# A change to a kernel

A Trainium2 kernel in raw Bass for eight cores. Each change is traced through the code before it is run; then its result is given, and at the end why.

## The inputs

From the reference program:

~~~python
D_MODEL = 1024
BATCH = 16
SEQ = 256
DEPTH = 4
DEC_BATCH = 8
DEC_SEQ = 1024
PAST_LEN = 256
GRID_W = 64
A_W = D_MODEL // 2
NA_HEADS = 8
NA_DH = (D_MODEL // 2) // NA_HEADS
NA_W = NA_HEADS * NA_DH
KH_MAX = 8
KW = 16
QB = 16
KB = QB + KW
POOL_W = D_MODEL // 2
POOL_WINDOWS = (2, 4, 8, 16)
N_POOL_GROUPS = 4
POOL_G = POOL_W // N_POOL_GROUPS
MLA_HEADS = 8
NOPE = 64
ROPE = 32
QK_DIM = NOPE + ROPE
V_DIM = 64
Q_LORA = 384
KV_LORA = 256
ROPE_BASE = 10000.0
MLP_HIDDEN = 4 * D_MODEL
N_EVEN = (DEPTH + 1) // 2
N_ODD = DEPTH // 2
Q_BLOCK = 128
DENSE_KEY_LIMIT = 1024
NEG_INF = -1e30
EPS = 1e-6
kernel_name = "hybrid_dit_prefix_ctx_step"
def setup_inputs(seed: int = 0) -> dict:
    key = jax.random.key(seed)
    ks = jax.random.split(key, 32)
    f32 = jnp.float32
    def nrm(k, shape, scale=1.0):
        return jax.random.normal(k, shape, f32) * scale
    def gain(k, shape):
        return 1.0 + 0.1 * jax.random.normal(k, shape, f32)
    D = D_MODEL
    even_in = 3 * A_W + 3 * NA_W
    odd_in = POOL_W + Q_LORA + KV_LORA + ROPE
    return {
        "x_prompt": nrm(ks[0], (BATCH, SEQ, D)),
        "x_sample": nrm(ks[1], (DEC_BATCH, DEC_SEQ, D)),
        "cache_na_k": nrm(ks[2], (DEC_BATCH, N_EVEN, PAST_LEN, NA_HEADS, NA_DH)),
        "cache_na_v": nrm(ks[3], (DEC_BATCH, N_EVEN, PAST_LEN, NA_HEADS, NA_DH)),
        "cache_mla_ckv": nrm(ks[4], (DEC_BATCH, N_ODD, PAST_LEN, KV_LORA)),
        "cache_mla_kpe": nrm(ks[5], (DEC_BATCH, N_ODD, PAST_LEN, ROPE)),
        "c": nrm(ks[6], (DEC_BATCH, D)),
        "c_ctx": nrm(ks[7], (D,)),
        "ada_w": nrm(ks[8], (DEPTH, D, 6 * D), 0.5 * D ** -0.5),
        "ada_b": nrm(ks[9], (DEPTH, 6 * D), 0.02),
        "norm1_g": gain(ks[10], (DEPTH, D)),
        "norm2_g": gain(ks[11], (DEPTH, D)),
        "mlp_w1": nrm(ks[12], (DEPTH, D, MLP_HIDDEN), D ** -0.5),
        "mlp_w2": nrm(ks[13], (DEPTH, MLP_HIDDEN, D), MLP_HIDDEN ** -0.5),
        "even_w_in": nrm(ks[14], (N_EVEN, D, even_in), D ** -0.5),
        "even_conv_w": nrm(ks[15], (N_EVEN, 3, A_W), 3 ** -0.5),
        "na_q_norm": gain(ks[16], (N_EVEN, NA_DH)),
        "na_k_norm": gain(ks[17], (N_EVEN, NA_DH)),
        "na_rpb": nrm(ks[18], (N_EVEN, NA_HEADS, 2 * KH_MAX - 1, 2 * KW - 1), 0.1),
        "even_w_out": nrm(ks[19], (N_EVEN, A_W + NA_W, D), (A_W + NA_W) ** -0.5),
        "odd_w_in": nrm(ks[20], (N_ODD, D, odd_in), D ** -0.5),
        "pool_w": nrm(ks[21], (N_ODD, N_POOL_GROUPS, POOL_G, POOL_G), POOL_G ** -0.5),
        "pool_scale": gain(ks[22], (N_ODD, POOL_W)),
        "q_a_norm": gain(ks[23], (N_ODD, Q_LORA)),
        "w_q_b": nrm(ks[24], (N_ODD, Q_LORA, MLA_HEADS * QK_DIM), Q_LORA ** -0.5),
        "kv_a_norm": gain(ks[25], (N_ODD, KV_LORA)),
        "w_kv_b": nrm(ks[26], (N_ODD, KV_LORA, MLA_HEADS * (NOPE + V_DIM)), KV_LORA ** -0.5),
        "mla_q_norm": gain(ks[27], (N_ODD, QK_DIM)),
        "mla_k_norm": gain(ks[28], (N_ODD, QK_DIM)),
        "odd_w_out": nrm(ks[29], (N_ODD, POOL_W + MLA_HEADS * V_DIM, D), (POOL_W + MLA_HEADS * V_DIM) ** -0.5),
    }
~~~

## The kernel

This version passes the check below. Parts that the changes do not touch are left out, as marked.

~~~python
from contextlib import ExitStack
import numpy as np
import concourse.bass as bass
import concourse.mybir as mybir
from concourse.bass_utils import run_bass_kernel_spmd
F32 = mybir.dt.float32
BF16 = mybir.dt.bfloat16
AF = mybir.ActivationFunctionType
ALU = mybir.AluOpType
AXX = mybir.AxisListType.X
NCORES = 8
D = 1024
# ... lines 13 to 15 left out
COST = dict(pe=0.0, act=0.62, dve=0.72, pool=1.1, sp=0.1)
class Book:
# ... lines 18 to 25 left out
    def done(self, name, *signal):
        self.total[name] = self.total.get(name, 0) + 1
        self.at[signal] = (name, self.total[name])
        self.by[signal] = self.step
        self.cost[self.step] = self.cost.get(self.step, 0.0) + COST[self.step[0]]
        return self.handle(name), 1
    def columns(self, n):
        self.cost[self.step] = self.cost.get(self.step, 0.0) + max(n / 2400.0 + 0.0025, 0.03)
    def landed(self, name, *signal, mb=1.0):
        self.total[name] = self.total.get(name, 0) + 16
        self.at[signal] = (name, self.total[name])
        self.by[signal] = self.step
        self.cost[self.step] = self.cost.get(self.step, 0.0) + (0.55 if self.step[0] == "pool" else 0.1)
        self.load[signal] = mb
        return self.handle(name), 16
    def after(self, engine, *signals):
        need = {}
        for s in signals:
            if s is None or self.counted is None:
                continue
            self.needs.setdefault(self.step, set()).add(s)
            name, v = self.counted[s]
            if v > self.seen.get((engine, name), 0):
                self.seen[engine, name] = need[name] = v
        return [(self.handle(name), v) for name, v in need.items()]
# ... lines 51 to 54 left out
    def take(self, what, *freed):
        slot = min(range(self.n), key=lambda k: self.until[k])
        self.i += 1
        before, self.freed[slot] = self.freed[slot], freed
        self.until[slot] = max([self.over.get(x, 0.0) for x in freed if x] + [0.001 * self.i])
        self.place[what] = slot
        return slot, before
    def of(self, what):
        return self.place[what] if what in self.place else self.placed.get(what, 0)
# ... lines 64 to 67 left out
        before, self.freed[b] = self.freed[b], freed
# ... lines 69 to 71 left out
    def take(self, zone, until, what, *freed):
        return self.hold(min(zone, key=lambda b: self.until[b]), until, what, *freed)
    def of(self, what):
        return self.place[what] if what in self.place else self.placed.get(what, 0)
# ... lines 76 to 94 left out
def later(book, due):
    due = {s: due.get(s, k) for s, k in book.planned.items()}
    for _ in range(60):
# ... lines 98 to 106 left out
def schedule(book, early):
# ... lines 108 to 110 left out
    over, start, clock, queue = {}, {}, dict(pe=0.0, act=0.0, dve=0.0, pool=0.0, sp=0.0), [0.0]
# ... lines 112 to 129 left out
    while any(heads.values()):
# ... lines 131 to 164 left out
GP = Group("P", [0], 4, [(0, 2), (2, 2)])
GS = Group("S", [1, 2], 8, [(0, 8)])
CPK = (("c", 16), ("adab", 192), ("n1g", 32), ("n2g", 32), ("convw", 24), ("gqna", 2), ("gkna", 2), ("pscale", 8),
       ("qag", 6), ("kvag", 4), ("gqn", 2), ("gkn", 2), ("gqr", 64), ("gkr", 64))
CPN = sum(n for _, n in CPK)
# ... lines 170 to 224 left out
def lay(T, span, steps):
    t0, t1 = span
    whole = sum(c for _, c in steps)
# ... lines 228 to 241 left out
def even_heads_S(l, cost_conv):
    steps = []
    for j in range(4):
        slots = [("cx" if n < 2 else "cb", j + 1, n, k) for n in range(3) for k in range(2)] if cost_conv and j < 3 else []
        for hf in range(2):
            for n, u in enumerate(UNITS[hf]):
                steps.append((("h", "S", l, j, hf, n), unit_cost(u)))
                if slots and n % 2 == 1:
                    kind, jj, w, k = slots.pop(0)
# ... lines 251 to 253 left out
def plan():
    T = {}
    st = []
    for G, w, k in ((GP, 0, 0), (GP, 1, 0), (GS, 0, 0), (GS, 1, 0), (GP, 2, 0), (GS, 0, 1), (GS, 1, 1), (GS, 2, 0)):
# ... lines 258 to 264 left out
        for G in (GP, GS):
            for k in range(G.nb):
                st += [(("cx", G.name, 0, j, k, w), MM) for w in range(2)]
        for G in (GP, GS):
# ... lines 269 to 282 left out
    for G, key in ((GP, "aP"), (GS, "aS")):
# ... lines 284 to 295 left out
    for l in (1, 3):
        for G, key in ((GP, "aP"), (GS, "aS")):
            n, S = G.name, G.name == "S"
            st = []
            def kvb(kb, nt):
                return [(("kn", n, l, kb, j), 1.2 if nt == 4 else 0.7) for j in range(4)] + \
# ... lines 302 to 319 left out
        for G, key in ((GP, "mP"), (GS, "mS")):
# ... lines 321 to 337 left out
        for G in (GP, GS):
# ... lines 339 to 370 left out
                        ("cx", g, l, j, nb - 1, 1))
                for jp in range(2):
                    add("WC", ("wb", own, l, jp), ("even_w_in", l // 2, 8 + jp * 3), T["cb", fi, l, 2 * jp, 0, 2],
                        T["cb", g, l, 2 * jp + 1, nb - 1, 2] + 2, ("cb", g, l, 2 * jp + 1, nb - 1, 2))
    free = {"WC": [0.0] * N_WC, "WB": [0.0] * N_WB, "WA": [0.0] * 8}
    held = {k: [None] * len(v) for k, v in free.items()}
    loads, slot = [], {}
    for t0, res, what, src, t1, freed, ncol in sorted(use, key=lambda u: u[0]):
        room = 6 if what[0] == "ada" and res == "WA" and what[2] >= 8 else len(free[res])
        s = min(range(room), key=lambda x: free[res][x])
        due = max(t0 - (30.0 if what[:2] == ("ada", 0) else LEAD), free[res][s] + 0.3)
        loads.append((due, res, s, what, src, held[res][s], ncol))
        slot[what] = (res, s)
        free[res][s], held[res][s] = max(t1, due), freed
    loads.sort(key=lambda x: x[0])
    return loads, slot
ROUNDS, EARLY = 3, 10.0
SZ, BZ, PZ, JZ = 19008, 13056, 4608, 14592
ARENA_W = SZ + PZ
WA_AT = (4096, 5120, 9984, 11008, 12032, 13056, 6144, 7168)
WB_AT = 8960
def build(depth=4):
    return built()[0]
def built(rounds=ROUNDS, early=EARLY):
# ... lines 395 to 401 stand in the diff
            counted, placed, was = book.at, places, due
            due = later(book, base)
            if same and was == due:
                break
        print("round", n, "passes", _ + 1, same)
        if n < rounds:
            base, over = schedule(book, early)
            due = base
            print("scheduled", max(base.values()))
    return nc, book, rings
def program(T, counted, placed, due, over):
    nc = bass.Bass("TRN2", target_bir_lowering=False)
    loads, slot = tiles(T)
    def din(name, shape):
        return nc.dram_tensor(name, list(shape), F32, kind="ExternalInput").ap()
    def dout(name, shape):
        return nc.dram_tensor(name, list(shape), F32, kind="ExternalOutput").ap()
    xin = din("xin", (128, 3, 4096))
    cpk = din("cpk", (128, CPN))
    src = dict(ada_w=din("ada_w", (4, 24, 128, 2048)), mlp_w1=din("mlp_w1", (4, 16, 128, 2048)),
               mlp_w2=din("mlp_w2", (4, 16, 128, 2048)), even_w_in=din("even_w_in", (2, 12, 128, 2048)),
               even_w_out=din("even_w_out", (2, 4, 128, 2048)), odd_w_in=din("odd_w_in", (2, 4, 128, 2048)),
               odd_w_in2=din("odd_w_in2", (2, 128, 1280)), odd_w_out=din("odd_w_out", (2, 4, 128, 2048)))
    rpbx = din("rpbx", (2, 16, 128, 480))
# ... lines 426 to 437 left out
    nak_out = dout("nak_out", (2, 512, 512))
    nav_out = dout("nav_out", (2, 512, 512))
    ckv_out = dout("ckv_out", (2, 256, 512))
    kpe_out = dout("kpe_out", (2, 512, 32))
    with ExitStack() as st:
        book = Book(nc, st, counted, due)
        done, landed, after = book.done, book.landed, book.after
        def sb(name, shape, dt=F32):
            return st.enter_context(nc.sbuf_tensor(name, list(shape), dt))
# ... lines 447 to 460 left out
        RS = sb("RS", (128, 2, 512))
        SQn = sb("SQn", (128, 2, 512), BF16)
        SQ = sb("SQ", (128, 2, 512), BF16)
        NT = sb("NT", (128, 2, 512))
        SM = sb("SM", (128, 4, 8))
        RT = sb("RT", (128, 512))
        RK = sb("RK", (128, 128))
        arena = sb("arena", (128, ARENA_W))
        rings = {}
        def ring(name, n):
            rings[name] = Ring(n, (placed or {}).get(name, {}), over)
            return rings[name]
        banks = rings["banks"] = Banks((placed or {}).get("banks", {}), over)
        rSQn, rSQ, rRN, rRS, rNT, rSM = ring("SQn", 2), ring("SQ", 2), ring("RN", 1), ring("RS", 2), ring("NT", 2), ring("SM", 4)
        def view(lo, shape, dt=F32):
# ... lines 476 to 486 left out
        def slots(lo, n, shape, dt=F32):
            w = 1
            for s in shape[1:]:
                w *= s
            w = w if dt == F32 else (w + 1) // 2
            return [view(lo + k * w, shape, dt) for k in range(n)]
        WSLOT = dict(WC=[WC[:, s, :].rearrange("p (k c) -> p k c", k=8) for s in range(N_WC)],
                     WA=[view(lo, (128, 8, 256), BF16) for lo in WA_AT],
                     WB=slots(WB_AT, N_WB, (128, 8, 256), BF16))
# ... lines 496 to 525 left out
        def mlp_mem(G, l):
            m = Mem()
            lo = 0 if G.name == "S" else SZ
            m.hid = slots(lo, 2, (128, 8, G.n), BF16)
            n = 3 if G.name == "S" else 2
            m.msk = slots(lo + 8 * G.n, n, (128, 512), BF16)
            m.rmsk = ring("msk%s%d" % (G.name, l), n)
            return m
        def values(m, V):
            m.V = V
            m.vpair = lambda vt: V[:, vt * 4:vt * 4 + 4, :].rearrange("p j (s e) -> p j s e", e=64)[:, :, 0:3:2, :]
            m.vo = lambda vt, h: V[:, vt * 4 + h // 2, (h % 2) * 64:(h % 2) * 64 + 128]
        def even_mem(G, l):
            m, n = Mem(), G.name
            S = n == "S"
            lo = 0 if S else SZ
            m.q, m.k, m.aT = slots(lo, 3, (128, 4, G.n), BF16)
            lo = 6 * G.n if S else (JZ if l == 0 else BZ)
            nv = G.nt + (2 if S else 0)
            values(m, view(lo, (128, nv * 4, 192), BF16))
            lo += nv * 384
            m.cg, m.ub = slots(lo, 2, (128, G.n))
            lo += 2 * G.n
            if S:
                m.kc = view(lo, (128, 4, 256), BF16)
# ... lines 551 to 556 stand in the diff
                m.tt, m.rtt = slots(lo + 960, 2, (128, 4, 960), BF16), ring("tt%d" % l, 2)
            m.att = m.q
            return m
        def odd_mem(G, l):
            m, n = Mem(), G.name
            S = n == "S"
            nk = (256 if S else 0) + G.n
            lo = 0 if S else SZ
            m.KT = view(lo, (96, 8, nk), BF16)
            m.QT = view(lo + 4 * nk, (96, 8, G.n), BF16)
            lo += 4 * nk + 4 * G.n
            if not S:
                m.wk = view(lo, (128, 2, 512), BF16)
                lo = BZ
            nv = nk // 128
            values(m, view(lo, (128, nv * 4, 192), BF16))
            lo += nv * 384
            z1 = lo
            if S:
                m.wk = view(lo, (128, 2, 512), BF16)
                lo += 512
            m.wq = view(lo, (128, 3, 768), BF16)
            m.wv = view(lo + 1152, (128, 2, 512), BF16)
            lo += 1664
            m.ck = view(lo, (128, 2, 512), BF16)
            m.ql = view(lo + 512, (128, 3, 512), BF16)
            m.qt, m.rqt = slots(lo + 1280, 2, (128, 8, 96), BF16), ring("qt%s%d" % (n, l), 2)
            m.kp, m.rkp = slots(lo + 2048, 2, (128, 192), BF16), ring("kp%s%d" % (n, l), 2)
            m.sqq, m.rsqq = slots(lo + 2240, 2, (128, 384), BF16), ring("sqq%s%d" % (n, l), 2)
# ... lines 586 to 597 left out
            m.Pr, m.rPr = slots(lo + 1536, k, (128, 1024 if S else 512), BF16), ring("Pr%s%d" % (n, l), k)
# ... lines 599 to 603 left out
        AM = {(G.name, l): (odd_mem if l % 2 else even_mem)(G, l) for G in (GP, GS) for l in range(DEPTH)}
# ... lines 605 to 611 left out
        tms = slots(0, 8, (128, 512))
# ... lines 613 to 642 left out
        def free_V(G, l):
            if l == 0:
                return [("ada", 0, 7)] if G is GS else []
            if G is GS:
                return [("mf", "S", l - 1, 1, 7), ("epv", l, 3, 1)]
            return [("osv", l - 1, 7, 9)]
        def free_conv(G, l):
            return free_V(G, l) if l or G is GP else [("ada", 0, 19)]
# ... lines 651 to 667 left out
        def tensor(pe):
# ... lines 669 to 733 left out
            def out_proj(G, l):
                g, m = G.name, AM[G.name, l]
                lo, hi = (m.pool, m.att) if l % 2 else (m.aT, m.att)
                for k in range(G.nb):
                    for n in range(8):
# ... lines 739 to 745 left out
                        wt, sl = tile("wo", g, l, n // 2), slice(k * 512, (k + 1) * 512)
                        for kc in range(8):
                            i = mm(bank(b), wt[:, kc, n % 2 * 128:n % 2 * 128 + 128], lo[:, kc, sl] if kc < 4 else hi[:, kc - 4, sl], kc == 0, kc == 7)
                        i.then_inc(*done("attention output in PSUM", *lab))
            def qk_groups(G, l):
                for which, k, j in qk_order(G, l):
# ... lines 752 to 760 left out
                    i.then_inc(*done("queries and keys in PSUM", *lab))
# ... lines 762 to 769 left out
            def v_groups(G, l):
                own = "PS" if l == 0 else G.name
                for vt in range(G.nt):
                    yield T["v", G.name, l, vt]
                    lab = ("v", G.name, l, vt)
                    b, before = banks.take(ATT, T["v", G.name, l, vt] + 3.2, lab, ("V",) + lab[1:], ("vo",) + lab[1:] if G.name == "P" else None)
# ... lines 776 to 782 left out
                    i.then_inc(*done("values in PSUM", *lab))
# ... lines 784 to 811 left out
            def even_P_scores(l):
                m = AM["P", l]
                for j in range(4):
                    for s in range(2):
                        yield T["h", "P", l, j, s]
                        lab = (l, j, s)
                        sc, before = pair_banks(j * 2 + s, T["h", "P", l, j, s] + 2.0, ("eps",) + lab, ("epx",) + lab)
                        for w in after("pe", *before, ("qkn", "P", l, 0, 0, j), ("qkc", l, j)):
# ... lines 820 to 824 left out
                        i.then_inc(*done("scores in PSUM", "eps", *lab))
            def even_P_sums(l):
                m = AM["P", l]
                for j in range(4):
                    for s in range(2):
# ... lines 830 to 837 left out
                        for a in range(2):
                            for c in range(2):
                                i = mm(bank(4 + a)[:, s * 256:(s + 1) * 256], m.vo(s * 2 + c, 2 * j + a),
# ... lines 841 to 864 left out
            def even_S_sums(l):
                m = AM["S", l]
                for j in range(4):
                    for hf in range(2):
                        for n, (kind, rg, b) in enumerate(UNITS[hf]):
# ... lines 870 to 880 left out
                            for a in range(2):
                                if kind == "c":
                                    i = mm(bank(4 + a), m.vo(vt, 2 * j + a), p[:, a * 512:(a + 1) * 512], n == 0, False, True)
                                else:
                                    c, r0, r1, u, i0 = rg
                                    av = bank(4 + a).rearrange("p (r x) -> p r x", x=64)
                                    i = mm(av[:, r0 - 8 * hf:r1 - 8 * hf, b * 24:b * 24 + 40], m.vo(vt, 2 * j + a),
                                           p[:, a * 512:a * 512 + (r1 - r0) * 40].rearrange("p (r x) -> p r x", x=40), False, n == 7, True)
                            i.then_inc(*done("attention sums in PSUM", "esv", *lab))
            def latents(G, l):
                g, S = G.name, G.name == "S"
                for k in range(G.nb):
                    hb = blk(G.tbs[k])
                    for kind, n in (("lk", 2), ("lq", 3)):
                        for c in range(n):
                            if kind == "lq" and c == 0:
# ... lines 897 to 906 left out
                                i.then_inc(*done("rotary keys in PSUM", *lab))
# ... lines 908 to 932 left out
            def key_groups(G, l):
                g, m = G.name, AM[G.name, l]
                for kb in ((0, 1, 2) if g == "S" else (0,)):
                    ncol = 256 if g == "S" and kb == 0 else 512
                    nt = ncol // 128
                    for j in range(4):
                        yield T["kn", g, l, kb, j]
                        lab = ("kn", g, l, kb, j)
                        b, before = banks.take(ATT, T["kn", g, l, kb, j] + 2.4, lab, ("knq",) + lab[1:], ("knK", g, l, kb, 2 * j), ("knK", g, l, kb, 2 * j + 1))
# ... lines 942 to 945 left out
                        i.then_inc(*done("keys in PSUM", *lab))
                    for t in range(nt):
# ... lines 948 to 954 left out
                        i.then_inc(*done("values in PSUM", *lab))
            def key_sums(G, l):
                g = G.name
                for kb in ((0, 1, 2) if g == "S" else (0,)):
                    nt = 2 if g == "S" and kb == 0 else 4
                    for j in range(4):
                        yield T["kn", g, l, kb, j] + LAG["ks"]
                        before = ()
                        if j == 0:
                            b, before = banks.take(ATT, T["kn", g, l, kb, 3] + LAG["kr"] + 0.6, ("kst", g, l, kb), ("rk", g, l, kb))
# ... lines 965 to 978 left out
                    i.then_inc(*done("turned keys in PSUM", "kT", g, l, kb))
# ... lines 980 to 1063 left out
            def odd_S_sums(l):
                m = AM["S", l]
                for h in range(8):
                    for c in range(10):
# ... lines 1068 to 1075 left out
                        for u in range(2):
                            i = mm(bank(4 + u), m.vo(c, h), p[:, u * 512:(u + 1) * 512], c == 0, c == 9, True)
# ... lines 1078 to 1090 left out
            def odd_P_sums(l):
                m = AM["P", l]
                for h in range(8):
                    for s in range(2):
# ... lines 1095 to 1101 left out
                        for c in range(2):
                            i = mm(bank(4 + h % 2)[:, s * 256:(s + 1) * 256], m.vo(2 * s + c, h), p[:, c * 256:(c + 1) * 256], c == 0, c == 1, True)
# ... lines 1104 to 1138 left out
        def scalar(act):
# ... lines 1140 to 1144 left out
            def rstd(name, what, npsum, need, inv_n, freed):
                s, before = (rRN if what[0] == "rstd" else rRS).take(what, freed)
                o = RT[:, :] if what[0] == "rstd" else RS[:, s, :]
                for w in after("act", *before, need, ("eps",)):
# ... lines 1149 to 1168 left out
            def norm_shifts(G, l, which, k):
# ... lines 1170 to 1173 left out
                for kc in range(8):
# ... lines 1175 to 1182 left out
                    else:
                        tm = NT[:, rNT.of(("tm",) + N + (kc,)), :]
# ... lines 1185 to 1223 left out
            def v_copies(G, l):
                g, m = G.name, AM[G.name, l]
                for vt in range(G.nt):
                    if G is GS and vt % 2:
                        continue
                    yield T["v", g, l, vt] + (2.75 if G is GP else 1.95)
                    for w in after("act", ("vo", g, l, vt) if G is GP else ("v", g, l, vt), *free_V(G, l)):
                        act.wait_ge(*w)
                    act.activation(out=m.vpair(vt), in_=psum("v", g, l, vt).rearrange("p (j s e) -> p j s e", j=4, s=2), func=AF.Copy).then_inc(
                        *done("values by ACT", "V", g, l, vt))
            def conv_copies(G, l, j):
                g, m, i = G.name, AM[G.name, l], l // 2
                for k in range(G.nb):
                    yield T["cx", g, l, j, k, 0] + MM + 0.2
                    sl = slice(k * 512, (k + 1) * 512)
                    o, x = m.cg[:, sl], psum("cx", g, l, j, k, 0)
                    need = [("aT", g, l, k, j - 1)] if j else free_conv(G, l)
                    for w in after("act", ("cx", g, l, j, k, 0), *need):
                        act.wait_ge(*w)
                    act.activation(out=rows(o) if G is GS else o, in_=grid(x) if G is GS else x, func=AF.Copy).then_inc(
                        *done("conv copies", "cg", g, l, j, k))
                yield T["cx", g, l, j, G.nb - 1, 1] + MM + 1.3
                for w in after("act", *[("ub", g, l, j, k) for k in range(G.nb)]):
                    act.wait_ge(*w)
                act.activation(out=m.cg[:, :], in_=m.ub[:, :], func=AF.Copy, scale=cw[:, i, 1, j:j + 1]).then_inc(*done("conv centre", "cw", g, l, j))
            def even_P_exps(l):
                m = AM["P", l]
                for j in range(4):
                    for s in range(2):
# ... lines 1253 to 1259 stand in the diff
            def tables(l):
                m = AM["S", l]
                for j in range(4):
                    for u in range(4):
                        yield T["h", "S", l, j, 0, 0] - LAG["tab"] + u * 0.7
                        a, b = u // 2, u % 2
                        if u == 0:
                            x, before = m.rtt.take(("tab", l, j), ("esm", l, j, 1, 7))
                            for w in after("act", *before):
                                act.wait_ge(*w)
                        for w in after("act", ("stg", l, j, u)):
                            act.wait_ge(*w)
                        act.activation(out=m.tt[x][:, a * 2, b * 480:b * 480 + 480], in_=m.stg[m.rstg.of(("stg", l, j, u))], func=AF.Exp).then_inc(
                            *done("bias tables", "tab", l, j, u))
            def even_S_exps(l):
                m = AM["S", l]
                for j in range(4):
                    for hf in range(2):
                        for n, (kind, rg, bb) in enumerate(UNITS[hf]):
                            yield T["h", "S", l, j, hf, n] + 0.5
                            lab = (l, j, hf, n)
                            x, before = m.rPr.take(("esx",) + lab, ("esv",) + lab)
                            for w in after("act", *before, ("ess",) + lab):
                                act.wait_ge(*w)
# ... lines 1284 to 1307 left out
            def rotary_key_copies(G, l):
                g, m = G.name, AM[G.name, l]
                for k in range(G.nb):
# ... lines 1311 to 1315 left out
                    act.activation(out=m.kraw[:, v0:v0 + 4, :], in_=psum("kpe", g, l, k)[:, 0:128].rearrange("p (q d) -> p q d", q=4), func=AF.Copy).then_inc(
                        *done("rotary keys", "kraw", g, l, k))
            def key_squares(G, l):
                g, m = G.name, AM[G.name, l]
                for kb in ((0, 1, 2) if G is GS else (0,)):
                    ncol = 256 if G is GS and kb == 0 else 512
                    c0 = vt0(G, kb) * 128
                    for j in range(4):
                        yield T["kn", g, l, kb, j] + 0.7
                        lab = (g, l, kb, j)
                        s, before = rSQ.take(("knq",) + lab, ("kst",) + lab)
                        for w in after("act", *before, ("kn",) + lab):
                            act.wait_ge(*w)
                        x = psum("kn", *lab)
# ... lines 1330 to 1332 left out
                        act.activation(out=m.KT[0:64, 2 * j, c0:c0 + ncol], in_=x[0:64, 0:ncol], func=AF.Copy, scale=gkn_sb[0:64, l // 2:l // 2 + 1]).then_inc(
                            *done("keys by ACT", "knK", g, l, kb, 2 * j))
            def value_copies(G, l):
                g, m = G.name, AM[G.name, l]
                for kb in ((0, 1, 2) if G is GS else (0,)):
                    for t in range(2 if G is GS and kb == 0 else 4):
# ... lines 1339 to 1344 left out
                        act.activation(out=m.vpair(vt), in_=psum("kv", g, l, kb, t).rearrange("p (j s e) -> p j s e", j=4, s=2), func=AF.Copy).then_inc(
                            *done("values by ACT", "V", g, l, vt))
            def key_rstd(G, l):
                g, m = G.name, AM[G.name, l]
                for k, kb in enumerate((0, 1, 2) if G is GS else (0,)):
                    nt, v0 = (2 if G is GS and kb == 0 else 4), vt0(G, kb)
                    yield T["kn", g, l, kb, 0]
# ... lines 1352 to 1356 left out
                    yield T["kn", g, l, kb, 3] + LAG["kr"]
                    f = m.rk[:, v0:v0 + nt, :].rearrange("p t h -> p (t h)")
                    for w in after("act", ("rks", g, l, kb), ("eps",)):
# ... lines 1360 to 1373 left out
            def query_squares(G, l):
                g, m = G.name, AM[G.name, l]
                for tt in range(G.nt):
# ... lines 1377 to 1384 left out
                    for w in after("act", ("qss", g, l, tt, 1), ("eps",)):
# ... lines 1386 to 1450 left out
        def vector(dve):
            def setup():
# ... lines 1453 to 1459 left out
                dve.memset(eps_sb[:], EPS).then_inc(*done("constants", "eps"))
# ... lines 1461 to 1483 left out
            def norm_scales(G, l, which, k):
# ... lines 1485 to 1493 left out
                else:
                    for kc in range(8):
                        yield htime(G, l, which, k, kc)
                        s, before = rNT.take(("tm",) + N + (kc,), ("h",) + N + (kc,))
# ... lines 1498 to 1500 left out
                        dve.scalar_tensor_tensor(out=NT[:, s, :], in0=yT[:, kc, blk(tb)], scalar=A[:, l, kc, G.m:G.m + 1], in1=r,
# ... lines 1502 to 1540 left out
                        yield T["mf", g, l, k, n] + MM + 0.3
                        y_update(G, l, n, tb, psum("mf", g, l, k, n), 40, ("ym", g, l, k, n), 0,
                                 [("mf", g, l, k, n), ("ym", g, l, 2, 3, G.nb - 1, 1)])
            def out_proj(G, l):
                g = G.name
                for k, tb in enumerate(G.tbs):
                    for n in range(8):
                        yield T["o", g, l, k, n] + MM + 0.3
                        last = ("ym", g, l - 1, G.nb - 1, 7) if l else None
                        y_update(G, l, n, tb, psum("o", g, l, k, n), 16, ("yo", g, l, k, n), 0, [("o", g, l, k, n), last, ("mod", l, 11)])
            def head_scales(G, l):
                g, m = G.name, AM[G.name, l]
                for h, k, b, ready, t in heads_of(G, l):
                    yield t + LAG["av"] + 2.6
                    pn = slice(0, 64) if h % 2 == 0 else slice(64, 128)
                    r = RS[pn, rRS.of(("hr", g, l, k, h)), :]
                    need = [] if l % 2 == 0 else [("u", g, l, G.nt - 1)]
                    for w in after("dve", ("hr", g, l, k, h), *need):
                        dve.wait_ge(*w)
                    dve.tensor_tensor(out=m.att[pn, h // 2, k * 512:(k + 1) * 512], in0=bank(b)[pn, :], in1=r, op=ALU.mult).then_inc(
                        *done("attention", "att", g, l, k, h))
            def qk_scales(G, l):
                for which, k, j in qk_order(G, l):
                    g, m, i = G.name, AM[G.name, l], l // 2
                    lab, sl = (g, l, which, k, j), slice(k * 512, (k + 1) * 512)
# ... lines 1566 to 1572 stand in the diff
                        dve.wait_ge(*w)
                    gain = (gqna_sb if which == 0 else gkna_sb)[:, i:i + 1]
                    if which == 0 and G is GS:
                        for b in range(2):
# ... lines 1577 to 1583 stand in the diff
                g, m = G.name, AM[G.name, l]
                for vt in range(G.nt):
# ... lines 1586 to 1595 stand in the diff
                        dve.tensor_copy(out=m.vpair(vt), in_=x.rearrange("p (j s e) -> p j s e", j=4, s=2)).then_inc(
                            *done("values by DVE", "V", g, l, vt))
            def conv(G, l, j):
                g, m, i = G.name, AM[G.name, l], l // 2
                S = G is GS
                for k in range(G.nb):
                    yield T["cx", g, l, j, k, 1] + MM + 0.3
                    sl, x = slice(k * 512, (k + 1) * 512), psum("cx", g, l, j, k, 1)
                    o, c = m.ub[:, sl], m.cg[:, sl]
                    if S:
                        o, c, x = rows(o), rows(c), grid(x)
                    prev = ("cw2", g, l, j - 1) if j else None
                    for w in after("dve", ("cx", g, l, j, k, 1), ("cg", g, l, j, k), prev):
                        dve.wait_ge(*w)
                    dve.tensor_tensor(out=o, in0=x, in1=c, op=ALU.mult).then_inc(*done("conv products", "ub", g, l, j, k))
                yield T["cx", g, l, j, G.nb - 1, 1] + MM + 2.4
                for tap, name in ((0, "cw0"), (2, "cw2")):
                    parts = [(0, 1024)] if S else [(0, 256), (256, 512)]
                    for w in after("dve", ("cw" if tap == 0 else "cw0", g, l, j)):
                        dve.wait_ge(*w)
                    for (a, b) in parts:
                        o = m.cg[:, a + 1:b] if tap == 0 else m.cg[:, a:b - 1]
                        u = m.ub[:, a:b - 1] if tap == 0 else m.ub[:, a + 1:b]
                        ins = dve.scalar_tensor_tensor(out=o, in0=u, scalar=cw[:, i, tap, j:j + 1], in1=o, op0=ALU.mult, op1=ALU.add)
                    ins.then_inc(*done("conv taps", name, g, l, j))
                for k in range(G.nb):
                    yield T["cb", g, l, j, k, 2] + MM + 0.3
                    sl, x = slice(k * 512, (k + 1) * 512), psum("cb", g, l, j, k, 2)
                    o, c = m.aT[:, j, sl], m.cg[:, sl]
# ... lines 1625 to 1662 left out
            def latent_scales(G, l):
                g, m, i = G.name, AM[G.name, l], l // 2
                for k in range(G.nb):
                    for kind, n in (("lk", 2), ("lq", 3)):
                        for c in range(n):
# ... lines 1668 to 1677 left out
                            else:
                                s, before = rNT.take(("lkn", l, c), ("ckp", l, c), ("ckvst", l, c))
                                o, need = NT[:, s, :], before
# ... lines 1681 to 1683 left out
            def keys(G, l):
                g, m, i = G.name, AM[G.name, l], l // 2
                for kb in ((0, 1, 2) if G is GS else (0,)):
                    ncol, nt, v0 = (256, 2, 0) if G is GS and kb == 0 else (512, 4, vt0(G, kb))
                    c0 = v0 * 128
                    yield T["kn", g, l, kb, 0] + 0.5
# ... lines 1690 to 1696 left out
                    for j in range(4):
                        yield T["kn", g, l, kb, j] + 1.9
                        for w in after("dve", ("knK", g, l, kb, 2 * j), ("gains",), *free_odd(G, l)):
                            dve.wait_ge(*w)
                        dve.tensor_scalar(out=m.KT[0:64, 2 * j + 1, c0:c0 + ncol], in0=psum("kn", g, l, kb, j)[64:128, 0:ncol],
                                          scalar1=gkn_sb[64:128, i:i + 1], scalar2=None, op0=ALU.mult).then_inc(*done("keys by DVE", "knK", g, l, kb, 2 * j + 1))
                    yield T["kn", g, l, kb, 3] + LAG["kr"] - 0.5
# ... lines 1704 to 1712 left out
            def value_copies(G, l):
                g, m = G.name, AM[G.name, l]
                for kb in ((0, 1, 2) if G is GS else (0,)):
                    for t in range(2 if G is GS and kb == 0 else 4):
# ... lines 1717 to 1722 left out
                        dve.tensor_copy(out=m.vpair(vt), in_=psum("kv", g, l, kb, t).rearrange("p (j s e) -> p j s e", j=4, s=2)).then_inc(
                            *done("values by DVE", "V", g, l, vt))
# ... lines 1725 to 1773 left out
            for G in (GP, GS):
                for l in range(DEPTH):
# ... lines 1776 to 1780 left out
                    else:
                        threads += [latent_scales(G, l), keys(G, l), value_copies(G, l), query_sums(G, l), query_scales(G, l), turned_queries(G, l),
                                    u_copies(G, l), pool_scales(G, l)]
            together(book, "dve", *threads)
        def gpsimd(pool):
# ... lines 1786 to 1793 left out
            def norm_shifts(G, l, which, k):
# ... lines 1795 to 1797 left out
                for kc in range(8):
# ... lines 1799 to 1803 left out
                    o, tm = hT[:, kc, blk(tb)], NT[:, rNT.of(("tm",) + N + (kc,)), :]
                    pool.tensor_scalar(out=grid(o) if blocks else o, in0=rows(tm) if blocks else tm, scalar1=mod[:, l, sh0 + kc, G.m:G.m + 1], scalar2=1.0,
                                       op0=ALU.add, op1=ALU.mult).then_inc(*done("GpSimd h", "h", *N, kc))
            def first_loads():
                for tb in range(3):
                    yield (-2.0, 36.0, 46.0)[tb]
                    pool.dma_start(out=yT[:, :, blk(tb)], in_=xin[:, tb].rearrange("p (c t) -> p c t", c=8)).then_inc(*landed("x%d loaded" % tb, "x", tb, mb=2.0))
                yield 60.0
                pool.dma_start(out=ident[:], in_=IDd).then_inc(*landed("ident loaded", "ident", mb=0.1))
            def weights():
                for due, res, s, what, key, before, ncol in loads:
# ... lines 1815 to 1825 left out
                    x = src[key[0]][key[1]] if key[2] is None else src[key[0]][key[1], key[2]]
                    pool.dma_start(out=WSLOT[res][s][:, :, 0:ncol], in_=x.rearrange("p (k c) -> p k c", k=8)).then_inc(
                        *landed("%s%d loaded" % (res, s), "tile", *what))
            def free_WB(what):
                l = what[2]
                return [("esv", l, 3, 1, 7)] if l % 2 == 0 else [("osv", l, 7, 9)]
            def value_ones(G, l):
                t = T["v", G.name, l, 0] if l % 2 == 0 else T["kn", G.name, l, 0, 0]
                yield t - 1.0
                for w in after("pool", *(free_odd(G, l) if l % 2 else free_V(G, l))):
                    pool.wait_ge(*w)
                pool.memset(AM[G.name, l].V[:, :, 64:128], 1.0).then_inc(*done("ones beside values", "Vones", G.name, l))
            def even_caches(l):
                m, i = AM["S", l], l // 2
                yield T["v", "S", l, 7] + 2.0 if l else SPAN["c0"][0] + 3.0
                for w in after("pool", *(free_conv(GS, l) + free_V(GS, l))):
                    pool.wait_ge(*w)
                pool.dma_start(out=m.kc, in_=nakT[i].rearrange("p (c t) -> p c t", c=4)).then_inc(*landed("cached keys loaded", "kc", l, mb=0.5))
                for s in range(2):
                    pool.dma_start(out=m.V[:, 32:40, s * 128:s * 128 + 64], in_=nav[i][:, s * 512:(s + 1) * 512].rearrange("p (v e) -> p v e", v=8)).then_inc(
                        *landed("cached values loaded", "nav", l, mb=0.25))
            def key_copies(l):
                m = AM["P", l]
                for j in range(4):
# ... lines 1850 to 1856 stand in the diff
                yield t - 9.0
                for w in after("pool", *free_odd(G, l)):
                    pool.wait_ge(*w)
                if G is GS:
                    pool.dma_start(out=m.ck[:, :, 0:256], in_=ckvT[i].rearrange("p (k c) -> p k c", k=2)).then_inc(*landed("cached latents loaded", "ckc", l, mb=0.25))
                pool.dma_start(out=m.wk, in_=wkb[i].rearrange("p (k c) -> p k c", k=2)).then_inc(*landed("key weights loaded", "wk", g, l, mb=0.5))
                pool.dma_start(out=m.wv, in_=wvb[i].rearrange("p (k c) -> p k c", k=2)).then_inc(*landed("value weights loaded", "wv", g, l, mb=0.5))
                yield t - 2.0
                pool.dma_start(out=m.wq, in_=wqb[i].rearrange("p (k c) -> p k c", k=3)).then_inc(*landed("query weights loaded", "wq", g, l, mb=1.1))
            def pool_loads(G, l):
                g, m, i = G.name, AM[G.name, l], l // 2
                yield T["u", g, l, 0] + 3.0
                for w in after("pool", *free_u(G, l), *free_odd(G, l)):
                    pool.wait_ge(*w)
                pool.dma_start(out=m.PA.rearrange("p a t -> p (a t)"), in_=PAd).then_inc(*landed("pool windows loaded", "PA", g, l))
                pool.dma_start(out=m.pw.rearrange("p a t -> p (a t)"), in_=poolw[i]).then_inc(*landed("pool maps loaded", "pw", g, l))
            def rotation_tables(l):
                m, i = AM["S", l], l // 2
                gq_b = lambda a, b: gqr_sb[:, i, a:b].unsqueeze(1).broadcast_to([128, 8, b - a])
                yield T["kn", "S", l, 0, 0] + 1.0
                for w in after("pool", ("cs", l), ("gains",), *free_odd(GS, l)):
                    pool.wait_ge(*w)
                cosv, sinv, TQ = m.cs[:, 0], m.cs[:, 1], m.TQ
                pool.tensor_tensor(out=TQ[:, 0, :, 0:16], in0=cosv, in1=gq_b(0, 16), op=ALU.mult)
# ... lines 1881 to 1886 left out
            def latent_copies(l):
                m = AM["P", l]
                for c in range(2):
# ... lines 1890 to 1892 left out
                    pool.tensor_copy(out=m.ck[:, c, :], in_=NT[:, rNT.of(("lkn", l, c)), :]).then_inc(*done("P latents", "ckp", l, c))
            def rotary_keys(G, l):
                g, m, i = G.name, AM[G.name, l], l // 2
                for kb in ((0, 1, 2) if G is GS else (0,)):
# ... lines 1897 to 1899 left out
                    yield T["kn", g, l, kb, 0] + 0.6
# ... lines 1901 to 1907 left out
                    if G is GP or kb == 0:
                        pool.tensor_tensor(out=kpv, in0=kr, in1=gk, op=ALU.mult).then_inc(*done("rotated keys", "kp", g, l, kb))
# ... lines 1910 to 1924 left out
                    pool.tensor_tensor(out=kpv[:, :, 16:32], in0=m1[:, :, 16:32], in1=m2[:, :, 16:32], op=ALU.add).then_inc(
                        *done("rotated keys", "kp", g, l, kb))
# ... lines 1927 to 1956 left out
                        threads += [key_copies(l)] if G is GP else [even_caches(l)]
                    else:
                        threads += [odd_loads(G, l), pool_loads(G, l), rotary_keys(G, l), rotary_queries(G, l)]
                        threads += [latent_copies(l)] if G is GP else [rotation_tables(l)]
            together(book, "pool", *threads)
        def sync(sp):
            stores = []
            def first_load():
                yield -3.0
                sp.dma_start(out=cst[:], in_=cpk).then_inc(*landed("constants loaded", "cst"))
            def table_loads(l):
                m, i = AM["S", l], l // 2
                for j in range(4):
                    for u in range(4):
                        yield T["h", "S", l, j, 0, 0] - LAG["tab"] - 5.0 + u * 0.7
                        s, before = m.rstg.take(("stg", l, j, u), ("tab", l, j, u))
                        for w in after("sp", *before, *free_tables(l)):
                            sp.wait_ge(*w)
                        sp.dma_start(out=m.stg[s], in_=rpbx[i, 4 * j + u]).then_inc(*landed("bias table %d loaded" % s, "stg", l, j, u))
            def odd_loads(l):
                m, i = AM["S", l], l // 2
                yield T["kn", "S", l, 0, 0] - 9.0
                for w in after("sp", *free_odd(GS, l)):
                    sp.wait_ge(*w)
# ... lines 1981 to 2001 stand in the diff
                    yield T["lk", "P", l, 0, 1] + LAG["ln"] + 0.8 * c + 1.0
                    for w in after("sp", ("lkn", "P", l, 0, c)):
                        sp.wait_ge(*w)
                    s = rNT.of(("lkn", l, c))
                    sp.dma_start(out=ckv_out[i, c * 128:(c + 1) * 128, :], in_=NT[:, s, :]).then_inc(*landed("NT%d stored" % s, "ckvst", l, c))
                yield T["kpe", "P", l, 0] + 8.0
                for w in after("sp", ("kraw", "P", l, 0)):
                    sp.wait_ge(*w)
                sp.dma_start(out=kpe_out[i].rearrange("(q p) d -> p q d", p=128), in_=m.kraw[:, 0:4, :]).then_inc(*landed("rotary keys stored", "kpest", l))
            def y_stores(G):
                for k, tb in enumerate(G.tbs):
                    for x in range(2):
                        n0 = x * 4
                        yield T["mf", G.name, 3, k, n0 + 3] + 3.5
                        for w in after("sp", ("ym", G.name, 3, k, n0 + 3)):
                            sp.wait_ge(*w)
                        sp.dma_start(out=y_out[:, n0:n0 + 4, blk(tb)], in_=yT[:, n0:n0 + 4, blk(tb)]).then_inc(
                            *landed("y stored", "yst", G.name, k, x))
            threads = [first_load(), y_stores(GP), y_stores(GS)]
            for l in (0, 2):
                threads += [table_loads(l), even_stores(l), value_stores(l)]
            for l in (1, 3):
                threads += [odd_loads(l), latent_stores(l)]
            together(book, "sp", *threads)
            ends = [("yst", G.name, k, x) for G in (GP, GS) for k in range(G.nb) for x in range(2)]
            ends += [("nakst", l, j) for l in (0, 2) for j in range(4)] + [("navst", l, vt) for l in (0, 2) for vt in range(4)]
            ends += [("ckvst", l, c) for l in (1, 3) for c in range(2)] + [("kpest", l) for l in (1, 3)]
            for w in after("sp", *ends):
                sp.wait_ge(*w)
# ... lines 2031 to 2088 left out
def _prep_core(inp, sh, c):
# ... lines 2090 to 2098 left out
    m["cpk"] = np.ascontiguousarray(np.concatenate([cp[k] for k, _ in CPK], 1))
# ... lines 2100 to 2106 left out
def kernel(**inputs):
# ... lines 2108 to 2117 left out
    res = run_bass_kernel_spmd(nc, in_maps, core_ids=list(range(NCORES)))
# ... lines 2119 to 2125 left out
    for c in range(NCORES):
# ... lines 2127 to 2129 left out
        for s in range(2):
            nak[2 * c + s] = np.asarray(R[c]["nak_out"])[:, :, s * 256:(s + 1) * 256].transpose(0, 2, 1).reshape(2, 256, 8, 64)
            nav[2 * c + s] = np.asarray(R[c]["nav_out"])[:, s * 256:(s + 1) * 256].reshape(2, 256, 8, 64)
# ... lines 2133 to 2135 left out
~~~

## The check

Each version is built for the chip and then run in the instruction-level simulator with its race detector on. The run must end, and the outputs must be finite and agree with the reference within bounds. A version can fail by a data race, a semaphore race, a deadlock, NaN or inf, wrong values, a read of memory that it has not written, or a refusal by the build. The simulator fills memory that was never written with NaN and refuses most reads of bytes that still belong to an earlier tile. The race detector takes semaphore waits and drains, with what follows from them, as order. Queue order serves between TensorE's matmuls and transposes, except in the row-tile case below; on another engine it does not order a compute instruction's write after an earlier compute instruction's read, whatever the distance. It also counts as data races, when nothing orders them, two engines on one PSUM bank and 32-partition quadrant, reads included; two matmuls from different row tiles of one tiling mode into one bank and quadrant; and two Pool instructions in which different Q7 cores both read or both write the same 16 partitions, the cores being counted from each operand's start partition. A wait on an engine's compute instruction covers its earlier compute instructions. Most reads of SBUF or PSUM bytes last written under another tensor's name are refused, padding included.

## Change 1, to the kernel above

~~~diff
--- before.py
+++ after.py
@@ -395,7 +395,7 @@
     T = plan()
     counted, placed, base, due, over = None, None, {}, {}, {}
     for n in range(rounds + 1):
-        for _ in range(12):
+        for _ in range(4 if n < rounds else 12):
             nc, book, rings = program(T, counted, placed, due, over)
             places = {k: r.place for k, r in rings.items()}
             same = counted == book.at and placed == places
@@ -551,6 +551,8 @@
                 lo += 512
             m.Pr = slots(lo, 3 if S else 2, (128, 1024), BF16)
             m.rPr = ring("Pr%s%d" % (n, l), 3 if S else 2)
+            if not S:
+                m.stage, m.rstage = slots(lo, 2, (128, 512)), ring("stage%d" % l, 2)
             lo += 512 * (3 if S else 2)
             if S:
                 m.stg, m.rstg = slots(lo, 2, (128, 480)), ring("stg%d" % l, 2)
@@ -1253,7 +1255,8 @@
                         yield T["h", "P", l, j, s] + 0.55
                         lab = (l, j, s)
                         x, before = m.rPr.take(("epx",) + lab, ("epv",) + lab)
-                        for w in after("act", *before, ("eps",) + lab, *free_V(GP, l)):
+                        stored = [(x, l, n) for x in ("qkc", "nakst", "navst") for n in range(4)]
+                        for w in after("act", *before, ("eps",) + lab, *free_V(GP, l), *stored):
                             act.wait_ge(*w)
                         b = banks.of(("eps",) + lab)
                         act.activation(out=m.Pr[x], in_=ps[:, b * 512:(b + 2) * 512], func=AF.Exp).then_inc(*done("exps", "epx", *lab))
@@ -1566,7 +1569,8 @@
                     yield T["qk", g, l, which, k, j] + LAG["qkn"]
                     r, x = RS[:, rRS.of(("qkr",) + lab), :], psum("qk", *lab)
                     if which == 1 and G is GP:
-                        s, before = rNT.take(("kn", l, j), ("qkc", l, j), ("nakst", l, j))
+                        s, before = m.rstage.take(("kn", l, j), ("qkc", l, j), ("nakst", l, j))
+                        before = list(before) + free_V(G, l)
                     else:
                         before = ()
                     for w in after("dve", ("qkr",) + lab, ("gqna",), *before, *free_q(G, l)):
@@ -1577,7 +1581,7 @@
                             ins = dve.scalar_tensor_tensor(out=rows(m.q[:, j, sl])[:, :, b], in0=grid(x)[:, :, b], scalar=gain, in1=grid(r)[:, :, b],
                                                            op0=ALU.mult, op1=ALU.mult)
                     else:
-                        o = m.q[:, j, sl] if which == 0 else (m.k[:, j, sl] if G is GS else NT[:, s, :])
+                        o = m.q[:, j, sl] if which == 0 else (m.k[:, j, sl] if G is GS else m.stage[s])
                         ins = dve.scalar_tensor_tensor(out=o, in0=x, scalar=gain, in1=r, op0=ALU.mult, op1=ALU.mult)
                     ins.then_inc(*done("normed queries and keys", "qkn", *lab))
             def v_copies(G, l):
@@ -1586,10 +1590,10 @@
                     yield T["v", g, l, vt] + 1.95
                     x = psum("v", g, l, vt)
                     if G is GP:
-                        s, before = rNT.take(("vo", l, vt), ("navst", l, vt))
-                        for w in after("dve", ("v", g, l, vt), *before):
+                        s, before = m.rstage.take(("vo", l, vt), ("navst", l, vt))
+                        for w in after("dve", ("v", g, l, vt), *before, *free_V(G, l)):
                             dve.wait_ge(*w)
-                        dve.tensor_copy(out=NT[:, s, :], in_=x).then_inc(*done("P values for the store", "vo", g, l, vt))
+                        dve.tensor_copy(out=m.stage[s], in_=x).then_inc(*done("P values for the store", "vo", g, l, vt))
                     elif vt % 2:
                         for w in after("dve", ("v", g, l, vt), *free_V(G, l)):
                             dve.wait_ge(*w)
@@ -1850,7 +1854,7 @@
                     yield T["qk", "P", l, 1, 0, j] + LAG["qkn"] + 1.0
                     for w in after("pool", ("qkn", "P", l, 1, 0, j), *free_q(GP, l)):
                         pool.wait_ge(*w)
-                    pool.tensor_copy(out=m.k[:, j, :], in_=NT[:, rNT.of(("kn", l, j)), :]).then_inc(*done("P keys", "qkc", l, j))
+                    pool.tensor_copy(out=m.k[:, j, :], in_=m.stage[m.rstage.of(("kn", l, j))]).then_inc(*done("P keys", "qkc", l, j))
             def odd_loads(G, l):
                 g, m, i = G.name, AM[G.name, l], l // 2
                 t = T["kn", "S", l, 0, 0] if G is GS else T["lk", g, l, 0, 0]
@@ -1981,21 +1985,21 @@
                 sp.dma_start(out=m.kraw[:, 0:2, :], in_=kpec[i].rearrange("p (c d) -> p c d", c=2)).then_inc(*landed("cached rotary keys loaded", "krc", l))
                 sp.dma_start(out=m.cs.rearrange("p a t d -> p (a t d)"), in_=CSd).then_inc(*landed("rotation tables loaded", "cs", l))
             def even_stores(l):
-                i = l // 2
+                i, m = l // 2, AM["P", l]
                 for j in range(4):
                     yield T["qk", "P", l, 1, 0, j] + LAG["qkn"] + 1.0
                     for w in after("sp", ("qkn", "P", l, 1, 0, j)):
                         sp.wait_ge(*w)
-                    s = rNT.of(("kn", l, j))
-                    sp.dma_start(out=nak_out[i, j * 128:(j + 1) * 128, :], in_=NT[:, s, :]).then_inc(*landed("NT%d stored" % s, "nakst", l, j))
+                    s = m.rstage.of(("kn", l, j))
+                    sp.dma_start(out=nak_out[i, j * 128:(j + 1) * 128, :], in_=m.stage[s]).then_inc(*landed("P keys %d stored" % s, "nakst", l, j))
             def value_stores(l):
-                i = l // 2
+                i, m = l // 2, AM["P", l]
                 for vt in range(4):
                     yield T["v", "P", l, vt] + 2.8
                     for w in after("sp", ("vo", "P", l, vt)):
                         sp.wait_ge(*w)
-                    s = rNT.of(("vo", l, vt))
-                    sp.dma_start(out=nav_out[i, vt * 128:(vt + 1) * 128, :], in_=NT[:, s, :]).then_inc(*landed("NT%d stored" % s, "navst", l, vt))
+                    s = m.rstage.of(("vo", l, vt))
+                    sp.dma_start(out=nav_out[i, vt * 128:(vt + 1) * 128, :], in_=m.stage[s]).then_inc(*landed("P values %d stored" % s, "navst", l, vt))
             def latent_stores(l):
                 i, m = l // 2, AM["P", l]
                 for c in range(2):
~~~

### Trace

1. The hunks, in order.
   - `built`: passes per non-final round are capped at 4; the final round keeps 12.
   - `even_mem`: for P, `m.stage` is two (128, 512) F32 slots at the same `lo` as `m.Pr`, with a new ring `stage%d`.
   - `even_P_exps`: ACT also waits on `qkc`, `nakst` and `navst`, n = 0..3.
   - `qk_scales`: P keys go to `m.stage[s]` instead of `NT`, with `free_V` added to the waits.
   - `v_copies` on DVE: P values go to `m.stage[s]`, with `free_V` added.
   - `key_copies` on Pool: the source becomes the stage slot.
   - `even_stores` and `value_stores` on SP: the source becomes the stage, and the semaphores become `P keys %d stored` and `P values %d stored`.

2. Pass cap. `book.at` and `placed` from an unfinished round only seed the next round, and `schedule` takes the book as it stands. The emitted program comes from round 3, which still has 12 passes ending on `if same and was == due`. Convergence is printed and not asserted, so a final round that fails to settle would leave stale counts. The printed lines do not settle that number; the final limit itself is unaltered.

3. Stage addresses.
   - For P, `nv` = 4, so V takes 4·384 = 1536 words; `cg` and `ub` take 1024.
   - Layer 0: 14592 + 2560 = 17152, so both `Pr` and `stage` span 17152..18176. Two Pr slots are 2·512 words and two stage slots are 2·512 words: an exact overlay.
   - Layer 2: 13056 + 2560 = 15616, giving 15616..16640.
   - Both end below SZ = 19008, and no arena word is added.

4. Does an exp write Pr over a stage slot still in use? The first exp (j=0, s=0) waits on every `("qkc", l, n)`, `("nakst", l, n)` and `("navst", l, n)`. The labels match the producers: `"qkc", l, j`, `"nakst", l, j`, `"navst", l, vt`. Pool has then read every key, and the DMAs have landed in full. The DVE writes precede those reads through `qkn` and `vo`. The comprehension's `x` is local to it in Python 3, so `m.Pr[x]` still uses the ring slot. Overlay closed for the first, middle and last exp.

5. Slot reuse inside the ring. There are eight takes per layer on two slots: four `kn`, four `vo`. The first two get an empty `before`. If `kn` 0 is in slot 0 and a `vo` takes slot 0 next, its `before` is (`qkc` 0, `nakst` 0), and both waits precede `dve.tensor_copy(out=m.stage[s]`. The next occupant waits on that `navst`. `list(before) + free_V(G, l)` is unpacked into `after` exactly as before. The readers use `m.rstage.of(("kn", l, j))` and `("vo", l, vt)`, the same keys as the takes, with `placed` as the fallback for functions emitted earlier.

6. Store semaphores. The Trainium skill's DMA page warns that two DMAs in flight on one semaphore can satisfy a wait early. Can two key stores of slot 0 be in flight together? A later occupant's DVE write waits on the earlier store, and the later DMA waits on that DVE write, so within a layer they are serial. Keys and values have separate names, so neither mixes with the other. Layer 2 starts with a fresh ring and an empty `before`, but all layer 0 stores were awaited by layer 0's exps, on which layer 2 depends. Counts go 16, 32 and so on, each increment after the earlier one completes. `NT%d stored` now serves only the latents.

7. Removed NT use. `rNT.take` for `tm` and `lkn` now sees only `tm` and `lkn` occupants, each naming its own frees. P values and keys no longer write NT, so no wait is lost.

8. Legality. Stage slots are F32 SBUF views of `arena`: DVE reads PSUM and writes SBUF with one PSUM tensor input (`in0=x`; `in1=r` is SBUF). Pool reads SBUF only, and SP moves F32 to F32 with no cast. All start at partition 0. Bytes stay under the name `arena`, and every stage byte read is written first by a whole-slot 512-column write.

9. Is the region free at the earlier time the stage is written? Layer 0: `free_V(GP, 0)` is `[]`. The printed early users, `tms` (0..4096) and the `WA_AT` slots (highest end 14080), do not reach 17152. S layer 0 ends its Pr at 14080, with `stg` at 14080..15040 and `tt` at 15040..18880, overlapping the stage. Its loads wait on `free_tables(l)`, which is left out, but all stage traffic precedes P's exps, so any wait that covers the old Pr use covers it.

10. Layer 2, 15616..16640. S layer 1 laid latents and queries there: `ck` at 15232, `ql` at 15744, `qt` at 16512. Both stage writers now wait on `free_V` = `("osv", 1, 7, 9)`, the last S sum, the same signal that released Pr, and V and `cg` beside it. The placement of `m.pool` and the other late odd-layer buffers is in left-out lines. If one lay here and were read after `osv`, an earlier writer would meet it; nothing printed places one there.

11. S layer 2 against P layer 2: S's Pr at 12544..14080 is below 15616, while `stg` and `tt` overlap the stage. Those follow `free_tables`, again after P's exps by step 9's argument.

12. Deadlock. ACT stalls at the first exp until all keys and values are stored. The producers are the PE `qk` and `v` groups, ACT's own `qkr`, DVE, Pool and SP. A cycle needs one of these held up by an exp or by work that waits for one, for example queued behind exp (0, 0) on ACT, behind sums (0, 0) on PE, or waiting for a PSUM bank freed by an exp. Each `after` records `self.needs`, which feeds `later` and `schedule`; their bodies are left out. Sums for s = 1 already need values 2 and 3, so the values come early; key group j=3 must now also precede the first sums. The chain `kn` → `qkc`/`nakst` → slot → exp contains no read of an exp result, so the data graph is acyclic. The extra `osv` wait on DVE likewise points backwards to layer 1, as the exps' did.

13. Weighing. The riskiest new access is the stage write over the Pr bytes: closed inside the layer by the `stored` waits, and before layer 2 by `free_V`. What remains open are the queue order of the last key group against the first exp, and late odd-layer buffers, both in unseen lines. No printed line shows a fault, so the forecast is that the version passes, with a hang or a data race as the lesser possibilities.

Verdict before the run: it passes the check (chance of passing: 71 in 100).

### Result

The version passed the check.

## Why change 1 passed

A near version failed with a data race:

~~~text
RaceCondition: Single-core race (core 0)
WRITE(arena) without proper synchronization with prior op READ(arena) which is Pool instruction #395, but this WRITE is only synchronized with Pool instructions through #390.
Prior Instruction I-24849 :  PL TensorCopy out=[dt.bfloat16@arena_set+41088:[[47232, 128], [1, 512]]] in=[dt.float32@arena_set+15616:[[23616, 128], [1, 512]]]  update:S[P keys]++1
Current Instruction I-18088 : ACT Activation out=[dt.bfloat16@arena_set+31232:[[47232, 128], [1, 1024]]] in=[dt.float32@psall_set:[[4096, 128], [1, 1024]], 0, 1, 0] func=ActivationFunctionType.Exp  update:S[exps]++1
~~~

From that version to this one:

~~~diff
--- before.py
+++ after.py
@@ -396,5 +396,5 @@
     counted, placed, base, due, over = None, None, {}, {}, {}
     for n in range(rounds + 1):
-        for _ in range(12):
+        for _ in range(4 if n < rounds else 12):
             nc, book, rings = program(T, counted, placed, due, over)
             places = {k: r.place for k, r in rings.items()}
@@ -1256,5 +1256,5 @@
                         lab = (l, j, s)
                         x, before = m.rPr.take(("epx",) + lab, ("epv",) + lab)
-                        stored = [("nakst", l, n) for n in range(4)] + [("navst", l, n) for n in range(4)]
+                        stored = [(x, l, n) for x in ("qkc", "nakst", "navst") for n in range(4)]
                         for w in after("act", *before, ("eps",) + lab, *free_V(GP, l), *stored):
                             act.wait_ge(*w)
~~~

In P's even memory the new stage shares its bytes with `m.Pr`: both are `slots(lo, 2, ...)`, and two (128, 1024) BF16 slots and two (128, 512) F32 slots each take 1024 words. The place most easily broken is therefore the first exp of a layer, which overwrites keys and values that Pool and the stores may still be reading. The line that holds it is `stored = [(x, l, n) for x in ("qkc", "nakst", "navst") for n in range(4)]`, spread into ACT's `after`.

The near version listed only `nakst` and `navst`. A key store waits on `("qkn", "P", l, 1, 0, j)`, as Pool's copy does, so the store's completion says nothing of that copy. Its message shows this: the prior read is a Pool TensorCopy at 15616, updating `P keys`, and the write is an ACT Exp at bf16 element 31232, which is word 15616. Layer 2's slot 0 starts there (13056 + 1536 + 1024 = 15616). ACT was ordered only through Pool #390, and the read was #395. The rule comes from the checker: only semaphore waits and drains, with what follows from them, order two engines.

The other differing line, the cap of 4 passes on the rounds before the last, can change the schedule that seeds the last round, but it adds no wait between Pool's copy and the exp.

On a chip. No chip run of this version is shown, and a pass in the simulator leaves that open.

The trace in hindsight. Step 4 decided it: it names the `qkc`, `nakst` and `navst` waits and pairs each with its producer, which is what the near version's race turns on.

Step 9's "all stage traffic precedes P's exps, so any wait that covers the old Pr use covers it" has the right order only because of the `stored` waits, and since `free_tables(l)` is left out, that it covers the old Pr use is a guess, not a false step. The same holds for step 11. Step 10's claim on late odd-layer buffers and step 2's on convergence also rest on left-out lines.

One detail is false: step 11 says that `stg` and `tt` overlap the stage, but `stg` spans 14080..15040, below 15616, so only `tt` does; the verdict does not turn on it. The pass settles for the simulator the doubts on `free_tables`, late odd-layer buffers, harm from stale counts in the final round and a hang at the first exp.

To carry over. When a staging buffer is laid over another buffer's bytes, list every reader of the stage, including a compute copy beside the DMA store, and check that the first overwriter waits on each of them.
